# Scaling of the one-hot batches moved from the Scalar engine to the Pool engine, interleaved with the expert gathers

A Trainium2 kernel in raw Bass, reviewed for correctness before it was run.

## The reference

~~~python
import jax, jax.numpy as jnp
from jax import lax
import numpy as np
D_MODEL = 1024
BATCH = 1
SEQ = 512
DEPTH = 1
DEC_BATCH = 8
DEC_SEQ = 16
PAST_LEN = 256
CHUNK = 64
D_A = 512
A_GROUPS = 4
A_GROUP_DIM = D_A // A_GROUPS
GMLP_CHUNK = 128
D_B = 512
B_HEADS = 8
B_HEAD_DIM = D_B // B_HEADS
CONV_WIDTH = 4
LRU_C = 8.0
D_IN = 2 * D_A + 2 * D_B
D_MIX = D_A + D_B
PEER_HEADS = 8
N_KEYS = 128
N_EXPERTS = N_KEYS * N_KEYS
D_KEY = 256
D_HALF = D_KEY // 2
PEER_TOPK = 16
PEER_BLOCK = 128
EPS = 1e-6
kernel_name = "hybrid_gmlp_rglru_peer_stream_step"
def rmsnorm(x, g):
    xf = x.astype(jnp.float32)
    y = xf * lax.rsqrt(jnp.mean(xf * xf, axis=-1, keepdims=True) + EPS) * g.astype(jnp.float32)
    return y.astype(x.dtype)
def gmlp_mix(z, g_v, w_s, b_s):
    u, v = jnp.split(z, 2, axis=-1)
    v = rmsnorm(v, g_v)
    bsz, t, _ = v.shape
    L = min(t, GMLP_CHUNK)
    n = t // L
    vc = v.reshape(bsz, n, L, A_GROUPS, A_GROUP_DIM)
    mask = jnp.tril(jnp.ones((L, L), dtype=w_s.dtype))
    w = w_s[:, :L, :L] * mask
    s = jnp.einsum("gnm,bcmgd->bcngd", w, vc) + jnp.transpose(b_s[:, :L])[None, None, :, :, None]
    return u * s.reshape(bsz, t, D_A), v
def causal_conv(xb, buf, w, b):
    t = xb.shape[1]
    xp = jnp.concatenate([buf.astype(xb.dtype), xb], axis=1)
    y = b + xp[:, 0:t] * w[0]
    for k in range(1, CONV_WIDTH):
        y = y + xp[:, k:k + t] * w[k]
    return y, xp[:, -(CONV_WIDTH - 1):]
def _lin_combine(left, right):
    a1, b1 = left
    a2, b2 = right
    return a1 * a2, a2 * b1 + b2
def rg_lru(xc, h0, w_a, b_a, w_i, b_i, lam):
    bsz, t, _ = xc.shape
    xh = xc.reshape(bsz, t, B_HEADS, B_HEAD_DIM)
    r = jax.nn.sigmoid(jnp.einsum("bthi,hij->bthj", xh, w_a).reshape(bsz, t, D_B) + b_a)
    i = jax.nn.sigmoid(jnp.einsum("bthi,hij->bthj", xh, w_i).reshape(bsz, t, D_B) + b_i)
    log_a = LRU_C * r.astype(jnp.float32) * jax.nn.log_sigmoid(lam.astype(jnp.float32))
    a = jnp.exp(log_a)
    bx = jnp.sqrt(-jnp.expm1(2.0 * log_a)) * (i * xc).astype(jnp.float32)
    a_cum, b_cum = lax.associative_scan(_lin_combine, (a, bx), axis=1)
    h = a_cum * h0.astype(jnp.float32)[:, None, :] + b_cum
    return h.astype(xc.dtype), h[:, -1].astype(h0.dtype)
def peer(h, w_q, k1, k2, u_tab, v_tab):
    bsz, t, d = h.shape
    n = bsz * t
    nb = -(-n // PEER_BLOCK)
    xt = jnp.pad(h.reshape(n, d), ((0, nb * PEER_BLOCK - n), (0, 0))).reshape(nb, PEER_BLOCK, d)
    def block(xb):
        q = (xb @ w_q).reshape(PEER_BLOCK, PEER_HEADS, 2, D_HALF)
        s1 = jnp.einsum("thd,kd->thk", q[:, :, 0], k1).astype(jnp.float32)
        s2 = jnp.einsum("thd,kd->thk", q[:, :, 1], k2).astype(jnp.float32)
        v1, i1 = lax.top_k(s1, PEER_TOPK)
        v2, i2 = lax.top_k(s2, PEER_TOPK)
        cand = (v1[..., :, None] + v2[..., None, :]).reshape(PEER_BLOCK, PEER_HEADS, PEER_TOPK * PEER_TOPK)
        cidx = (i1[..., :, None] * N_KEYS + i2[..., None, :]).reshape(PEER_BLOCK, PEER_HEADS, PEER_TOPK * PEER_TOPK)
        top_s, sel = lax.top_k(cand, PEER_TOPK)
        eidx = jnp.take_along_axis(cidx, sel, axis=-1)
        g = jax.nn.softmax(top_s, axis=-1)
        u = u_tab[eidx]
        act = jax.nn.gelu(jnp.einsum("thkd,td->thk", u, xb).astype(jnp.float32))
        coef = (g * act).astype(xb.dtype)
        return jnp.einsum("thk,thkd->td", coef, v_tab[eidx])
    out = lax.map(block, xt).reshape(nb * PEER_BLOCK, d)[:n]
    return out.reshape(bsz, t, d)
def layer(x, conv_buf, h0, g_mix, w_in, g_v, w_s, b_s, conv_w, conv_b, w_a, b_a, w_i, b_i, lam,
          g_out_a, g_out_b, w_out, g_ffn, w_q, k1, k2, u_tab, v_tab):
    h = rmsnorm(x, g_mix)
    z = h @ w_in
    za = z[..., :2 * D_A]
    xb = z[..., 2 * D_A:2 * D_A + D_B]
    gate = z[..., 2 * D_A + D_B:]
    ya, v_rows = gmlp_mix(jax.nn.gelu(za), g_v, w_s, b_s)
    xc, new_buf = causal_conv(xb, conv_buf, conv_w, conv_b)
    yb, h_last = rg_lru(xc, h0, w_a, b_a, w_i, b_i, lam)
    yb = yb * jax.nn.gelu(gate)
    mix = jnp.concatenate([rmsnorm(ya, g_out_a), rmsnorm(yb, g_out_b)], axis=-1) @ w_out
    x = x + mix
    x = x + peer(rmsnorm(x, g_ffn), w_q, k1, k2, u_tab, v_tab)
    return x, new_buf, h_last, v_rows
def setup_inputs(seed: int = 0) -> dict:
    key = jax.random.key(seed)
    ks = jax.random.split(key, 32)
    f32 = jnp.float32
    nrm = lambda k, shape, s: jax.random.normal(k, shape, f32) * s
    gain = lambda k, shape: 1.0 + 0.01 * jax.random.normal(k, shape, f32)
    a0 = jax.random.uniform(ks[13], (DEPTH, D_B), f32, 0.9, 0.999) ** (1.0 / LRU_C)
    lam = jnp.log(a0) - jnp.log1p(-a0)
    return {
        "x_prompt": jax.random.normal(ks[0], (BATCH, SEQ, D_MODEL), f32),
        "x_sample": jax.random.normal(ks[1], (DEC_BATCH, DEC_SEQ, D_MODEL), f32),
        "state_conv": jax.random.normal(ks[2], (DEPTH, DEC_BATCH, CONV_WIDTH - 1, D_B), f32),
        "state_lru": 0.5 * jax.random.normal(ks[3], (DEPTH, DEC_BATCH, D_B), f32),
        "g_mix": gain(ks[4], (DEPTH, D_MODEL)),
        "w_in": nrm(ks[5], (DEPTH, D_MODEL, D_IN), D_MODEL ** -0.5),
        "g_v": gain(ks[6], (DEPTH, D_A)),
        "w_s": nrm(ks[7], (DEPTH, A_GROUPS, GMLP_CHUNK, GMLP_CHUNK), GMLP_CHUNK ** -0.5),
        "b_s": 1.0 + 0.1 * jax.random.normal(ks[8], (DEPTH, A_GROUPS, GMLP_CHUNK), f32),
        "conv_w": nrm(ks[9], (DEPTH, CONV_WIDTH, D_B), CONV_WIDTH ** -0.5),
        "conv_b": nrm(ks[10], (DEPTH, D_B), 0.02),
        "w_a": nrm(ks[11], (DEPTH, B_HEADS, B_HEAD_DIM, B_HEAD_DIM), B_HEAD_DIM ** -0.5),
        "b_a": nrm(ks[12], (DEPTH, D_B), 0.02),
        "w_i": nrm(ks[14], (DEPTH, B_HEADS, B_HEAD_DIM, B_HEAD_DIM), B_HEAD_DIM ** -0.5),
        "b_i": nrm(ks[15], (DEPTH, D_B), 0.02),
        "lam": lam,
        "g_out_a": gain(ks[16], (DEPTH, D_A)),
        "g_out_b": gain(ks[17], (DEPTH, D_B)),
        "w_out": nrm(ks[18], (DEPTH, D_MIX, D_MODEL), D_MIX ** -0.5),
        "g_ffn": gain(ks[19], (DEPTH, D_MODEL)),
        "w_q": nrm(ks[20], (DEPTH, D_MODEL, PEER_HEADS * D_KEY), D_MODEL ** -0.5),
        "k_sub1": nrm(ks[21], (DEPTH, N_KEYS, D_HALF), D_HALF ** -0.5),
        "k_sub2": nrm(ks[22], (DEPTH, N_KEYS, D_HALF), D_HALF ** -0.5),
        "u_tab": nrm(ks[23], (DEPTH, N_EXPERTS, D_MODEL), D_MODEL ** -0.5),
        "v_tab": nrm(ks[24], (DEPTH, N_EXPERTS, D_MODEL), PEER_HEADS ** -0.5),
        "g_final": gain(ks[25], (D_MODEL,)),
    }
def reference(x_prompt, x_sample, state_conv, state_lru, g_mix, w_in, g_v, w_s, b_s, conv_w, conv_b,
              w_a, b_a, w_i, b_i, lam, g_out_a, g_out_b, w_out, g_ffn, w_q, k_sub1, k_sub2,
              u_tab, v_tab, g_final):
    xp = x_prompt
    xs = x_sample
    conv_p, lru_p, conv_s, lru_s, vrows_s = [], [], [], [], []
    for l in range(DEPTH):
        p = (g_mix[l], w_in[l], g_v[l], w_s[l], b_s[l], conv_w[l], conv_b[l], w_a[l], b_a[l],
             w_i[l], b_i[l], lam[l], g_out_a[l], g_out_b[l], w_out[l], g_ffn[l], w_q[l],
             k_sub1[l], k_sub2[l], u_tab[l], v_tab[l])
        buf0 = jnp.zeros((xp.shape[0], CONV_WIDTH - 1, D_B), xp.dtype)
        h00 = jnp.zeros((xp.shape[0], D_B), xp.dtype)
        xp, cb, hl, _ = layer(xp, buf0, h00, *p)
        conv_p.append(cb)
        lru_p.append(hl)
        xs, cb, hl, vr = layer(xs, state_conv[l], state_lru[l], *p)
        conv_s.append(cb)
        lru_s.append(hl)
        vrows_s.append(vr)
    y_prompt = rmsnorm(xp, g_final)
    y_sample = rmsnorm(xs, g_final)
    new_conv_prompt = jnp.stack(conv_p)
    new_lru_prompt = jnp.stack(lru_p)
    new_conv_sample = jnp.stack(conv_s)
    new_lru_sample = jnp.stack(lru_s)
    new_gmlp_v_sample = jnp.stack(vrows_s)
    return (y_prompt, y_sample, new_conv_prompt, new_lru_prompt, new_conv_sample, new_lru_sample, new_gmlp_v_sample)
_drawn_inputs = setup_inputs
def setup_inputs(seed=0):
    import zlib
    import numpy as np
    out = dict(_drawn_inputs(seed))
    spreads = {}
    factors = {'g_mix': 10.779,
     'g_v': 30.24,
     'b_a': 7.835,
     'b_i': 6.561,
     'g_out_a': 30.649,
     'g_out_b': 31.888,
     'g_ffn': 25.224,
     'g_final': 174.883,
     'conv_b': 3.157}
    for name, (base, spread) in spreads.items():
        noise = np.random.default_rng([zlib.crc32(name.encode()), seed]).standard_normal(out[name].shape)
        drawn = base * np.exp(spread * noise) if base else spread * noise
        out[name] = __import__('jax').numpy.asarray(drawn.astype(out[name].dtype))
    for name, factor in factors.items():
        out[name] = (out[name] * factor).astype(out[name].dtype)
    return out
~~~

## The kernel before

This version passed the check below.

Parts that the change does not touch are left out, as marked.

~~~python
from contextlib import ExitStack
import concourse.bass as bass
from concourse import mybir
F32 = mybir.dt.float32
I32 = mybir.dt.int32
U32 = mybir.dt.uint32
ALU = mybir.AluOpType
ACT = mybir.ActivationFunctionType
AX_X = mybir.AxisListType.X
P = 128
D = 1024
DC = D // P
DH = 512
HC = DH // P
GROUPS = 4
TILES = 5
NB, NT = 8, 16
TAPS = 4
HIST = TAPS - 1
SEGS = NT + HIST
HEADS = 8
TOPK = 16
SLOTS = HEADS * TOPK
PAIRS = SLOTS // 2
RING = 6
DIAGS = 4
PW = 512
WBUFS = 3
EPS = 1e-6
LOWEST = -3.0e38
LRU_C = 8.0
NORMS = 9
FRONTS = [(0,), (1, 2), (3, 4)]
FRONT_OF = {t: f for f, ts in enumerate(FRONTS) for t in ts}
ROUNDS = [4, 8, 8]
ROUND_BASE = [0, 4, 12, 20]
OUT_BASE = [0, 2, 6, 10]
X_PLACE = [0, 1, 2, 3, 0]
IDX_PLACE = [0, 2, 3, 0, 1]
SPARSE = [0, 3, 4]
DENSE = (1, 2)
DTOK = len(DENSE) * P
BLOCKS = 64
VRING = 5
BATCH = 8
BATCHES = DTOK // BATCH
LAST = [0, 3, 1, 2, 4]
BANK = [dict(xb=0, gate=2, r=1, i=3, v=0, u=2, spat=1, ya=3, ssq=3),
# ... lines 49 to 52 left out
STEPS = 33
XB, GATE, VV, UU, OUT0, OUT1, WQ0 = 0, 1, 2, 3, 4, 5, 6
PIECES = 10
PIECE_START = {4: XB, 6: GATE, 10: VV, 13: UU, 20: OUT0, 24: OUT1}
PIECE_END = {5: XB, 7: GATE, 11: VV, 14: UU, 23: OUT0, 25: OUT1}
def rounds_steps(f):
    return 5 * (ROUNDS[f] - 1) + 10
def weave():
# ... lines 61 to 67 left out
    for s in range(SLOTS):
        put.append((s, ("dot", s)))
        put.append((s + 1.01, ("mix", s)))
    for x in range(10, rounds_steps(0)):
# ... lines 72 to 77 left out
    for u in range(DTOK):
        put.append((b + 0.1 + u / 2, ("udot", u)))
    put.append((b + 0.05, ("adopt", 1)))
    put.append((b + SLOTS / 2 + 0.05, ("adopt", 2)))
# ... lines 82 to 93 left out
        put.append((b - 3 + 16 * r + 2.7 * k + 0.07, ("II", 2, x)))
    put.append((b + 0.01, ("prep",)))
    put.append((b + 0.02, ("adopt", 3)))
    s = SLOTS
    for h in range(2):
        for n in range(64):
            put.append((b + 0.1 + n, ("dot", s + n)))
            put.append((b + 1.11 + n, ("mix", s + n)))
        for n in range(BATCHES):
            put.append((b + 1.5 + 1.9 * n, ("fill", h, n)))
        b += 64
        for n in range(64):
            put.append((b + 0.1 + 1.5 * n, ("dot", s + 64 + n)))
            put.append((b + 1.61 + 1.5 * n, ("mix", s + 64 + n)))
        for n in range(BLOCKS):
            put.append((b + 0.7 + 1.5 * n, ("block", h, n)))
        b += 96
        s += SLOTS
        if h == 0:
            put.append((b + 0.0, ("flush", 0)))
            put.append((b + 0.05, ("adopt", 4)))
            put.append((b + 2.02, ("take", 3)))
            put.append((b + 5.02, ("norm", 3)))
    put.append((b + 2.0, ("flush", 1)))
    put.append((b + 2.1, ("take", 4)))
    put.append((b + 2.2, ("norm", 1)))
    put.append((b + 2.3, ("norm", 2)))
    put.append((b + 2.4, ("norm", 4)))
    put.sort(key=lambda e: e[0])
    return order + [item for _, item in put]
ORDER = weave()
def by_vector(s):
    t, k = divmod(s, SLOTS)
    return k % 4 == 2 if t == 0 else k >= SLOTS // 2
WHOLE = len(SPARSE) * SLOTS
ON_PE = [sum(not by_vector(k) for k in range(s + 1)) for s in range(WHOLE)]
ON_DVE = [s + 1 - ON_PE[s] for s in range(WHOLE)]
GATHERS = ([("whole", s) for s in range(SLOTS)] + [("u", u) for u in range(DTOK)]
           + [("whole", s) for s in range(SLOTS, WHOLE)])
def ring_places():
    place, lay, begun, at = {}, {}, {}, 0
    for g in GATHERS:
        n = 2 if g[0] == "whole" else 1
        begun[at] = begun.get(at, 0) + 1
        place[g] = (at, begun[at], lay.get(at + n - 1))
        for h in range(at, at + n):
            lay[h] = g
        at = (at + n) % (2 * RING)
    return place
PLACE = ring_places()
def piece_edges():
    first, done = [], {}
    for item in ORDER:
        if item[0] == "I":
            _, f, p = item
            if p in PIECE_START:
                first.append((f, PIECE_START[p]))
            if p in PIECE_END:
                done[f, PIECE_END[p]] = len(done) + 1
        if item[0] == "II" and item[1] < 2:
            _, f, x = item
            per = ROUNDS[f] // 4
            for r in range(ROUNDS[f]):
                if x == 5 * r and r % per == 0:
                    first.append((f, WQ0 + r // per))
                if x == 5 * r + 1 and r % per == per - 1:
                    done[f, WQ0 + r // per] = len(done) + 1
        if item[0] == "Q":
            _, r, part = item
            if part == 0 and r % 2 == 0:
                first.append((2, WQ0 + r // 2))
            if part == 1 and r % 2 == 1:
                done[2, WQ0 + r // 2] = len(done) + 1
    return first, done
FIRST_USE, DONE_AT = piece_edges()
PARKED = WBUFS + RING // 2
def buffers():
    place, held, fills = {}, {}, [0] * PARKED
    for n, piece in enumerate(FIRST_USE):
        b = n if n < PARKED else min(range(WBUFS), key=lambda k: DONE_AT[held[k]])
        fills[b] += 1
        place[piece] = (b, fills[b], held.get(b))
        held[b] = piece
    return place
BUFFER = buffers()
COLS = {}
# ... lines 180 to 184 left out
NCOLS = _at
class Steps:
    def __init__(self, eng, own, held):
        self.eng, self.own, self.held = eng, own, held
        self.count, self.last = 0, None
    def after(self):
        if self.last is not None:
            self.eng.wait_ge(*self.last)
    def need(self, product):
        self.eng.wait_ge(*product)
        self.eng.sem_inc(self.held, 1)
    def step(self, ins):
        self.count += 1
# ... lines 198 to 204 left out
def hybrid_layer(nc, x_all, cols, conv_state, lru_state, w_in, w_out, w_q, ws_t, w_a, w_i, keys_t, rows, experts,
                 y_all, v_rows, state_sample, state_prompt):
    with ExitStack() as ctx:
        def sb(name, shape, dt=F32):
            return ctx.enter_context(nc.sbuf_tensor(name, [P] + shape, dt))
        def sem(name):
            return ctx.enter_context(nc.semaphore(name))
# ... lines 212 to 224 left out
        tmpB = part(23568, 2048).rearrange("p (j n) -> p j n", j=2)
        cm = part(0, BLOCKS * DTOK).rearrange("p (i t) -> p i t", i=BLOCKS)
        vring = part(16384, VRING * D).rearrange("p (r n) -> p r n", r=VRING)
        hot2 = part(16384, 2048).rearrange("p (b k n) -> p b k n", b=2, k=BATCH)
        hot1 = part(18432, 1024).rearrange("p (b k n) -> p b k n", b=2, k=BATCH)
        qall = part(21520, 4096).rearrange("p (r n) -> p r n", r=HEADS)
        xt = sb("xt", [4, D])
# ... lines 232 to 234 left out
        qT = sb("qT", [3 * DTOK])
        idT = qT[:].rearrange("p (q t) -> p q t", q=3)
        g_ffn = sb("g_ffn", [D])
        g_fin = sb("g_fin", [D])
# ... lines 239 to 278 left out
        cand = pick[:, 0:512].rearrange("p (h k) -> p h k", h=2)
        left = pick[:, 512:1024].rearrange("p (h k) -> p h k", h=2)
        eqm = pick[:].rearrange("p (k a) -> p k a", a=TOPK)
        ws_s = pick[:, 0:GROUPS * P].rearrange("p (g n) -> p g n", g=GROUPS)
        accY = ctx.enter_context(nc.psum_tensor("accY", [P, 2, 512], F32))
        pb = ctx.enter_context(nc.psum_tensor("pb", [P, 4, 512], F32))
        pq = ctx.enter_context(nc.psum_tensor("pq", [P, 512], F32))
        psc = ctx.enter_context(nc.psum_tensor("psc", [P, 512], F32))
# ... lines 287 to 301 left out
        dve_held = sem("dve_held")
        pool_held = sem("pool_held")
        squares = sem("squares")
        h_done = sem("h_done")
# ... lines 306 to 344 left out
        idT_done = sem("idT_done")
        hot_done = sem("hot_done")
        hot_scaled = sem("hot_scaled")
        filled = sem("filled")
        kept = sem("kept")
# ... lines 350 to 422 left out
        def _(sp):
# ... lines 424 to 429 left out
            for n, (f, k) in enumerate(FIRST_USE):
# ... lines 431 to 445 left out
                if (f, k) == (2, VV):
                    load_x(4)
            for n in range(2 * BLOCKS):
                if n < VRING:
                    sp.wait_ge(idT_done, 1)
                    sp.wait_ge(prep_turned, 1)
                if n % BLOCKS < VRING:
                    sp.wait_ge(filled, BATCHES * (n // BLOCKS + 1) if n % VRING < 3 else 1)
                if n >= VRING:
                    sp.wait_ge(blocks, n - VRING + 1)
                sp.dma_start(vring[:, n % VRING], experts[n * P:(n + 1) * P, D:2 * D]).then_inc(v_in[n % VRING], 16)
            sp.wait_ge(v_out, 16)
            sp.wait_ge(st_out, 32)
            for t in range(TILES):
                sp.wait_ge(y_out[t], 16)
        @block.gpsimd
        def _(pool):
            nc.gpsimd.memset(eps[:], EPS).then_inc(eps_set, 1)
            nc.gpsimd.memset(ident[:], 0.0).then_inc(pool_set, 1)
            pool.wait_ge(pool_set, 1)
            nc.gpsimd.affine_select(out=ident[:], in_=ident[:], compare_op=ALU.not_equal, fill=1.0, base=0,
                                    pattern=[[-1, P]], channel_multiplier=1).then_inc(pool_set, 1)
            nc.gpsimd.iota(ids[:, 0:P], [[1, P]], 0, 0).then_inc(pool_set, 1)
            nc.gpsimd.memset(ones[:], 1.0).then_inc(pool_set, 1)
            nc.gpsimd.memset(ws_s, 0.0).then_inc(pool_set, 1)
            nc.gpsimd.memset(wab[:], 0.0).then_inc(pool_set, 1)
            nc.gpsimd.memset(wib[:], 0.0).then_inc(pool_set, 1)
            nc.gpsimd.memset(last_p[:], 0.0).then_inc(pool_set, 1)
            pool.wait_ge(pool_set, 5)
            for b in range(NB):
                pool.dma_start(ws_s[b * NT:(b + 1) * NT, :, b * NT:(b + 1) * NT],
                               ws_t[0:NT, :, 0:NT]).then_inc(ws_in, 16)
            pool.dma_start(g_ffn[:], rows[0:1, 0:D].to_broadcast([P, D])).then_inc(rows_in, 16)
            pool.dma_start(keys[:], keys_t).then_inc(rows_in, 16)
            pool.dma_start(g_fin[:], rows[0:1, D:2 * D].to_broadcast([P, D])).then_inc(rows_in, 16)
            pool.dma_start(ws[:], ws_t).then_inc(wsp_in, 16)
            for spatial, loaded, count in ((ws_s, ws_in, 16 * NB), (ws[:], wsp_in, 16)):
                pool.wait_ge(loaded, count)
                nc.gpsimd.affine_select(out=spatial, in_=spatial, compare_op=ALU.is_ge, fill=0.0, base=0,
                                        pattern=[[0, GROUPS], [1, P]], channel_multiplier=-1).then_inc(pool_set, 1)
            for g in GATHERS:
                kind, s = g
                at, _, lay = PLACE[g]
                t, k = SPARSE[s // SLOTS] if kind == "whole" else DENSE[s // SLOTS], s % SLOTS
                f = FRONT_OF[t]
                per = SLOTS // ROUNDS[f]
                if k % per == 0:
                    pool.wait_ge(idx_ready, ROUND_BASE[f] + k // per + 1)
                    pool.sem_inc(pool_held, 1)
                if lay:
                    freed(pool, lay)
                    pool.sem_inc(pool_held, 1)
                index = bass.IndirectOffsetOnAxis(ap=idc[:, IDX_PLACE[t], k:k + 1], axis=0)
                if kind == "whole":
                    nc.gpsimd.indirect_dma_start(ring[:, at // 2], None, experts, index).then_inc(gat[at], 16)
                else:
                    nc.gpsimd.indirect_dma_start(half(g), None, halves, index).then_inc(gat[at], 16)
        @block.vector
        def _(v):
            st = Steps(v, dve_step, dve_held)
            V = nc.vector
            v.wait_ge(par_in, 16)
            V.tensor_scalar(lt[:, 0], col("lam", 0, HC), -1.0, None, ALU.mult).then_inc(dve_set, 1)
            v.wait_ge(dve_set, 1)
            V.tensor_tensor(lt[:, 1], lt[:, 0], col("lam", 0, HC), ALU.min).then_inc(dve_set, 1)
            v.wait_ge(act_set, 1)
            V.tensor_scalar(lt[:, 3], lt[:, 2], 2.0, None, ALU.add).then_inc(dve_set, 1)
            v.wait_ge(dve_set, 3)
            V.reciprocal(lt[:, 4], lt[:, 3]).then_inc(dve_set, 1)
            v.wait_ge(dve_set, 4)
            V.tensor_tensor(lt[:, 5], lt[:, 4], lt[:, 2], ALU.mult).then_inc(dve_set, 1)
            v.wait_ge(dve_set, 5)
            V.tensor_tensor(lt[:, 3], lt[:, 5], lt[:, 5], ALU.mult).then_inc(dve_set, 1)
            v.wait_ge(dve_set, 6)
            V.tensor_scalar(lt[:, 4], lt[:, 3], 1.0 / 17.0, None, ALU.mult).then_inc(dve_set, 1)
            done = 7
            for k in (15, 13, 11, 9, 7, 5, 3):
                v.wait_ge(dve_set, done)
                V.scalar_tensor_tensor(out=lt[:, 4], in0=lt[:, 4], scalar=1.0 / k, in1=lt[:, 3], op0=ALU.add,
                                       op1=ALU.mult).then_inc(dve_set, 1)
                done += 1
            v.wait_ge(dve_set, done)
            V.scalar_tensor_tensor(out=lt[:, 4], in0=lt[:, 4], scalar=1.0, in1=lt[:, 5], op0=ALU.add,
                                   op1=ALU.mult).then_inc(dve_set, 1)
            V.tensor_scalar(lt[:, 0], col("lam", 0, HC), 0.0, LRU_C, ALU.min, ALU.mult).then_inc(dve_set, 1)
            done += 2
            v.wait_ge(dve_set, done)
            V.scalar_tensor_tensor(out=lamc[:], in0=lt[:, 4], scalar=-2.0 * LRU_C, in1=lt[:, 0], op0=ALU.mult,
                                   op1=ALU.add).then_inc(dve_set, 1)
            v.wait_ge(pool_set, 3)
            V.tensor_copy(iota[:], ids[:, 0:P]).then_inc(dve_set, 1)
            v.wait_ge(dve_set, done + 2)
            conv = [None] * HC
            def front(f, p):
                ts = FRONTS[f]
                nt, w = len(ts), width(f)
                nb = NB if f == 0 else 1
# ... lines 543 to 548 left out
                if p == 3:
                    v.wait_ge(turned, 3 * f + 1)
                    per = 512 // w
                    for b in range(nt, 2 * nt):
                        out = hT[:, b * per:(b + 1) * per, 0:w]
                        g = par[:, b * per:(b + 1) * per].unsqueeze(2).to_broadcast([P, per, w])
                        ins = V.tensor_tensor(out, pb[:, b].rearrange("p (c t) -> p c t", c=per), g, ALU.mult)
                    ins.then_inc(hTv_done, 1)
# ... lines 557 to 642 left out
                for n, at in enumerate((23, 24, 25, 26)):
                    h, j = divmod(n, 2)
                    if p == at and j < nt:
                        v.wait_ge(out_done, OUT_BASE[f] + h * nt + j + 1)
                        c = slice(h * 512, h * 512 + 512)
# ... lines 648 to 690 left out
            def top_eight(t, srcs, outs, idxs, lefts, after):
                o = slice(8 * t, 8 * t + 8)
                made = []
                for e in range(2):
                    st.need(after[e])
                    made.append(st.step(V.max(outs[e][:, o], srcs[e])))
                for e in range(2):
                    st.need(made[e])
                    made[e] = st.step(V.max_index(idxs[e][:, o], outs[e][:, o], srcs[e]))
                if t == 0:
                    for e in range(2):
                        made[e] = st.step(V.match_replace(lefts[e], outs[e][:, o], srcs[e], LOWEST))
                return made
            def best_keys(h):
                srcs = [psc[:, (2 * h + e) * P:(2 * h + e + 1) * P] for e in range(2)]
                lefts = [srow[:, e] for e in range(2)]
                outs, idxs = [vals[:, h, e] for e in range(2)], [idx8[:, h, e] for e in range(2)]
                made = top_eight(0, srcs, outs, idxs, lefts, [st.last, st.last])
                top_eight(1, lefts, outs, idxs, None, made)
            def best_sums():
                st.after()
                made = [st.step(V.tensor_tensor(cand[:, h].rearrange("p (a b) -> p a b", a=TOPK),
                                                vals[:, h, 0].unsqueeze(2).to_broadcast([P, TOPK, TOPK]),
                                                vals[:, h, 1].unsqueeze(1).to_broadcast([P, TOPK, TOPK]), ALU.add))
# ... lines 715 to 749 left out
            def weights(f, r):
# ... lines 751 to 753 left out
                st.step(V.tensor_tensor(by_unit(gc, f, r), gexp[:], gsum[:, 1].unsqueeze(2).to_broadcast(
                    [P, 2, TOPK]), ALU.mult))
            def dot(s):
                g = "whole", s
                if s % SLOTS == 0:
# ... lines 759 to 805 left out
            def one_hot(h, n):
# ... lines 807 to 809 left out
                if h == 1 and n == 0:
                    v.wait_ge(blocks, BLOCKS)
                if k >= 2:
                    v.wait_ge(filled, k - 1)
# ... lines 814 to 816 left out
                V.tensor_tensor(hot1[:, k % 2], iota[:, h * BLOCKS:(h + 1) * BLOCKS].unsqueeze(1).to_broadcast(
                    [P, BATCH, BLOCKS]), idT[:, 0, a].unsqueeze(2).to_broadcast([P, BATCH, BLOCKS]), ALU.is_equal
                                ).then_inc(hot_done, 1)
            def flush(h):
                v.wait_ge(blocks, BLOCKS * (h + 1))
                if h == 1:
                    v.wait_ge(flushed, 2)
# ... lines 824 to 841 left out
            for item in ORDER:
                if item[0] == "I":
                    front(item[1], item[2])
                elif item[0] == "II":
                    retrieve(item[1], item[2])
                elif item[0] == "dot":
                    dot(item[1])
                elif item[0] == "udot":
                    dot_u(item[1])
                elif item[0] == "mix":
                    if by_vector(item[1]):
                        add_v(item[1])
                elif item[0] == "prep":
                    prepare()
                elif item[0] == "fill":
                    one_hot(item[1], item[2])
                elif item[0] == "flush":
# ... lines 859 to 866 left out
        def _(a):
            A = nc.scalar
# ... lines 869 to 871 left out
            for w, sbw in ((w_a, wab), (w_i, wib)):
                for e in range(2):
                    a.dma_start(sbw[64 * e:64 * e + 64, :, 64 * e:64 * e + 64],
                                w.rearrange("(m e) i j -> e i m j", e=2)[e]).then_inc(wab_in, 16)
            a.dma_start(g_v[:], rows[0:1, 2 * D:2 * D + DH].to_broadcast([P, DH])).then_inc(gv_in, 16)
            a.wait_ge(eps_set, 1)
            a.wait_ge(dve_set, 2)
            A.activation(lt[:, 2], lt[:, 1], ACT.Exp).then_inc(act_set, 1)
            def mean_root(f, k, srcs, outs, j, width):
# ... lines 881 to 884 left out
                A.activation(rms[:, j, 0:len(srcs)], ssq[:, j, 0:len(srcs)], ACT.Sqrt, bias=eps[:, 0:1],
                             scale=1.0 / width).then_inc(squares, 1)
            def front(f, p):
                ts = FRONTS[f]
# ... lines 889 to 894 left out
                if p == 1:
                    a.wait_ge(h_done, 2 * f + 1)
                    for j in js:
                        ins = A.activation(tmpA[:, j], xt[:, X_PLACE[ts[j]]], ACT.Copy, scale=rs[:, 0, j:j + 1])
                    ins.then_inc(h_done, 1)
                if p == 3:
# ... lines 901 to 903 left out
                    for c in range(HC):
                        ins = A.activation(hT[:, c, 0:w], pflat[:, c * w:(c + 1) * w], ACT.Copy, scale=par[:, c:c + 1])
                    ins.then_inc(hTa_done, 1)
                if p == 6:
# ... lines 908 to 910 left out
                    if f == 0:
                        xs = xbuf[:, :, 0:NB * SEGS].rearrange("p m (b s) -> p m b s", b=NB)
                        A.activation(xs[:, :, :, 0:HIST],
                                     last_s[:, :, 0:NB * HIST].rearrange("p m (b k) -> p m b k", b=NB), ACT.Copy)
                    for m in range(HC):
                        src = pflat[:, m * w:(m + 1) * w]
                        if f == 0:
                            src = src.rearrange("p (b s) -> p b s", b=NB)
                        ins = A.activation(tap(m, HIST, f), src, ACT.Copy)
                    ins.then_inc(copied, 1)
                    a.wait_ge(copied, f + 1)
                    for m in range(HC):
                        ins = A.activation(xc_of(m, f), tap(m, 0, f), ACT.Identity, bias=col("conv_b", m),
                                           scale=col("conv_w", m * TAPS))
                    ins.then_inc(tapped, 1)
                if p == 8:
# ... lines 927 to 949 left out
                if p == (10 if f == 0 else 13):
                    a.wait_ge(sig_done, 2 * f + 1)
                    for fn, out in ((ACT.Tanh, th(f)), (ACT.Exp, a_t(f))):
                        for m in range(HC):
                            c = slice(m * w, (m + 1) * w)
                            ins = A.activation(out[:, c], r_t(f)[:, c], fn, scale=lamc[:, m:m + 1])
                    ins.then_inc(exps_done, 1)
                    a.wait_ge(exps_done, f + 1)
# ... lines 958 to 963 left out
                if p == 14:
                    a.wait_ge(growth_done, f + 1)
                    A.activation(th(f), th(f), ACT.Sqrt, scale=-1.0).then_inc(root_done, 1)
                if p == 17:
                    a.wait_ge(ya_done, f + 1)
                    mean_root(f, 5, [ya[:, j] for j in js], [pb[:, BANK[f]["spat"] + j] for j in js], 2, DH)
                if p == 18:
# ... lines 971 to 973 left out
                    for c in range(HC):
                        o = 512 * BANK[f]["ya"] + c * w
                        ins = A.activation(vflat[:, c * w:(c + 1) * w], pflat[:, o:o + w], ACT.Copy,
                                           scale=col("g_a", c))
                    ins.then_inc(yaT_done, 1)
                if p == 19:
                    a.wait_ge(yb_done, f + 1)
                    A.activation(r_t(f), th(f), ACT.Square).then_inc(ybsq_done, 1)
                    for m in range(HC):
                        c = slice(m * w, (m + 1) * w)
                        ins = A.activation(xc[:, c], th(f)[:, c], ACT.Copy, scale=col("g_b", m))
                    ins.then_inc(ybT_done, 1)
                if p == 22:
                    a.wait_ge(ssqb_done, f + 1)
                    A.activation(rms[:, 3, 0:nt], pb[:, BANK[f]["ssq"], 0:nt], ACT.Sqrt, bias=eps[:, 0:1], scale=1.0 / DH
                                 ).then_inc(squares, 1)
                if p == 27:
                    a.wait_ge(added, OUT_BASE[f] + 2 * nt)
                    mean_root(f, 8, [xt[:, X_PLACE[t]] for t in ts], [tmpA[:, j] for j in js], 4, D)
                if p == 30:
# ... lines 994 to 997 left out
                    for b in range(nt):
                        ins = A.activation(h2T[:, b * per:(b + 1) * per, 0:w],
                                           pb[:, b].rearrange("p (c t) -> p c t", c=per), ACT.Copy)
                    ins.then_inc(hTa_done, 1)
                if p == 14 and f == 0:
                    a.wait_ge(v_done, 1)
                    a.dma_start(v_rows, vg[:, 0]).then_inc(v_out, 16)
                if p == 23 and f == 0:
                    a.wait_ge(st_ready, 1)
                    a.dma_start(state_sample, last_s[:].rearrange("p m s -> p (m s)")).then_inc(st_out, 16)
                if p == 23 and f == 2:
                    a.wait_ge(st_ready, 3)
                    a.dma_start(state_prompt, last_p[:].rearrange("p m s -> p (m s)")).then_inc(st_out, 16)
            def retrieve(f, x):
                for r in range(ROUNDS[f]):
                    n = ROUND_BASE[f] + r
                    if x == 5 * r + 2 and f < 2:
                        a.wait_ge(q_done, n + 1)
                        if n:
                            a.wait_ge(sc_done, n)
                        A.activation(qT[:, 0:512], pq[:], ACT.Copy).then_inc(qT_done, 1)
                    if x == 5 * r + 8:
                        a.wait_ge(best_done, n + 1)
                        for h in range(2):
                            ins = A.activation(gexp[:, h], best[:, h], ACT.Exp, bias=nmax[:, h:h + 1],
                                               accum_out=gsum[:, 0, h:h + 1])
                        ins.then_inc(soft_done, 1)
            def keep_q(r):
                n = ROUND_BASE[2] + r
                a.wait_ge(q_done, n + 1)
                A.activation(qall[:, r], pq[:], ACT.Copy).then_inc(qT_done, 1)
            def gelu(s):
                a.wait_ge(dots, s + 1)
                e, k = s % 8, s % SLOTS
                A.activation(ge[:, e:e + 1], zt[:, e:e + 1], ACT.Gelu_apprx_tanh).then_inc(egelu, 1)
                a.wait_ge(egelu, s + 1)
                if s >= 8 and by_vector(s - 8):
                    a.wait_ge(vadds, ON_DVE[s - 8])
                A.activation(coef[:, e:e + 1], ge[:, e:e + 1], ACT.Copy,
                             scale=gc[:, IDX_PLACE[SPARSE[s // SLOTS]], k:k + 1]).then_inc(coefs, 1)
                if not by_vector(s):
                    n = ON_PE[s]
                    a.wait_ge(coefs, s + 1)
                    if n > DIAGS:
                        a.wait_ge(vdone, n - DIAGS)
                    A.activation(diag[:, (n - 1) % DIAGS], ident[:], ACT.Copy, scale=coef[:, e:e + 1]
                                 ).then_inc(diags, 1)
            def prepare():
                a.wait_ge(udots, DTOK)
                A.activation(zd[:], zd[:], ACT.Gelu_apprx_tanh).then_inc(zd_done, 1)
                a.wait_ge(prep_turned, 1)
                A.activation(qT[:, 0:512], pb[:, 0], ACT.Copy)
                A.activation(qT[:, 512:768], pb[:, 1, 0:256], ACT.Copy).then_inc(idT_done, 1)
            def scale_hot(h, n):
                k = BATCHES * h + n
                a.wait_ge(hot_done, k + 1)
                for i in range(BATCH):
                    ins = A.activation(hot1[:, k % 2, i], hot1[:, k % 2, i], ACT.Copy,
                                       scale=idT[:, 2, n * BATCH + i:n * BATCH + i + 1])
                ins.then_inc(hot_scaled, 1)
            def keep(h, n):
                k = BATCHES * h + n
                a.wait_ge(filled, k + 1)
                A.activation(cm[:, :, n * BATCH:(n + 1) * BATCH], pb[:, k % 4].rearrange("p (k i) -> p i k", k=BATCH),
                             ACT.Copy).then_inc(kept, 1)
            def square_y(t):
                n = LAST.index(t)
                a.wait_ge(y_taken, n + 1)
                A.activation(junk[:], xt[:, X_PLACE[t]], ACT.Square, accum_out=yrms[:, n, 0:1]).then_inc(y_sq, 1)
                a.wait_ge(y_sq, 2 * n + 1)
                A.activation(yrms[:, n, 1:2], yrms[:, n, 0:1], ACT.Sqrt, bias=eps[:, 0:1], scale=1.0 / D
                             ).then_inc(y_sq, 1)
            def store_y(t):
                a.wait_ge(y_ready, LAST.index(t) + 1)
                a.dma_start(y_all[t * P:(t + 1) * P, :], xt[:, X_PLACE[t]]).then_inc(y_out[t], 16)
            for item in ORDER:
                if item[0] == "I":
                    front(item[1], item[2])
                elif item[0] == "II":
                    retrieve(item[1], item[2])
                elif item[0] == "dot":
                    gelu(item[1])
                elif item[0] == "Q":
                    if item[2] == 2:
                        keep_q(item[1])
                elif item[0] == "prep":
                    prepare()
                elif item[0] == "fill":
                    scale_hot(item[1], item[2])
                    if item[2]:
                        keep(item[1], item[2] - 1)
                    if item[2] == BATCHES - 1:
                        keep(item[1], item[2])
                elif item[0] == "flush":
                    if item[1]:
                        for t in DENSE:
                            square_y(t)
                elif item[0] == "take":
                    square_y(item[1])
                elif item[0] == "norm":
                    store_y(item[1])
        @block.tensor
        def _(t):
            T = nc.tensor
            def piece(f, k):
                b, fill, _ = BUFFER[f, k]
                t.wait_ge(piece_in[b], 16 * fill)
                return piece_place(f, k)
            def turn(src, bank, n, w):
                for c in range(n):
                    for j in range(w // P):
                        o = bank * 512 + c * w + j * P
                        ins = T.transpose(pflat[:, o:o + P], src[:, j, c * P:(c + 1) * P], ident[:])
                return ins
            def by_channel(f, k, bank, half):
                w = width(f)
                wt = piece(f, k)
                for m in (2 * half, 2 * half + 1):
                    o = bank * 512 + m * w
                    for c in range(DC):
                        ins = T.matmul(pflat[:, o:o + w], wt[:, c, m * P:(m + 1) * P], hT[:, c, 0:w], start=c == 0,
                                       stop=c == DC - 1)
                if half:
                    ins.then_inc(piece_done, 1)
            def by_token(f, k, j):
                wt = piece(f, k)
                b = BANK[f]["v" if k == VV else "u"]
                for c in range(DC):
# ... lines 1126 to 1142 left out
            def front(f, p):
# ... lines 1144 to 1157 left out
                for e, at in ((0, 9), (1, 9 if f == 0 else 12)):
                    if p == at:
                        if e and f:
                            t.wait_ge(sig_done, 2 * f + 1)
                        elif not e:
# ... lines 1163 to 1171 left out
                if p == 10:
                    t.wait_ge(gelus, 3 * f + 1)
                if p in (10, 11) and p - 10 < nt:
                    by_token(f, VV, p - 10)
                if p == 13 and f:
                    t.wait_ge(sig_done, 2 * f + 2)
                if p in (13, 14) and p - 13 < nt:
                    by_token(f, UU, p - 13)
                if p == 15:
# ... lines 1181 to 1197 left out
                if p == 21:
# ... lines 1199 to 1206 left out
                    out_b(f, 0, 0)
                if p == 23 and f:
                    out_a(f, 0, 1)
                    t.wait_ge(squares, NORMS * f + 7)
                    out_b(f, 0, 1)
                if p in (24, 25) and p - 24 < nt:
                    j = p - 24
                    if f:
# ... lines 1215 to 1223 left out
            def queries(f, r, first):
# ... lines 1225 to 1227 left out
                n = ROUND_BASE[f] + r
                if r == 0 and first:
                    t.wait_ge(hTa_done, 2 * f + 2)
                    t.wait_ge(hTv_done, 2 * f + 2)
                wt = piece(f, WQ0 + r // heads)
                if n and first:
                    t.wait_ge(qT_done, n)
                for q in range(0, per // 2) if first else range(per // 2, per):
# ... lines 1236 to 1241 left out
            def retrieve(f, x):
                w = width(f)
                for r in range(ROUNDS[f]):
                    n = ROUND_BASE[f] + r
                    if f < 2 and x in (5 * r, 5 * r + 1):
                        queries(f, r, x == 5 * r)
                    if x == 5 * r + 4:
# ... lines 1249 to 1260 left out
            def turn_prepared():
# ... lines 1262 to 1266 left out
                ins.then_inc(prep_turned, 1)
            def fill(h, n):
                k = BATCHES * h + n
                if k == 0:
                    t.wait_ge(idT_done, 1)
                if n == 0 and h == 1:
                    t.wait_ge(flushed, 2)
                t.wait_ge(hot_scaled, k + 1)
                if k >= 4:
                    t.wait_ge(kept, k - 3)
                for i in range(BATCH):
                    ins = T.matmul(pb[:, k % 4, i * BLOCKS:(i + 1) * BLOCKS], hot2[:, k % 2, i], hot1[:, k % 2, i],
                                   start=True, stop=True)
                ins.then_inc(filled, 1)
            def add_block(h, i):
                n = BLOCKS * h + i
                if i == 0:
                    t.wait_ge(kept, BATCHES * (h + 1))
                t.wait_ge(v_in[n % VRING], 16 * (n // VRING + 1))
                for j in range(2):
                    for k in range(2):
                        ins = T.matmul(pb[:, 2 * j + k], cm[:, i, j * P:(j + 1) * P],
                                       vring[:, n % VRING, k * 512:(k + 1) * 512], start=i == 0, stop=i == BLOCKS - 1)
                ins.then_inc(blocks, 1)
            def weigh(s):
# ... lines 1292 to 1320 left out
def kernel(**inputs):
# ... lines 1322 to 1347 left out
    args = [nc.dram_tensor(k, x.shape, mybir.dt.from_np(x.dtype), kind="ExternalInput").ap() for k, x in feed.items()]
    outs = {"y_all": (TILES * P, D), "v_rows": (P, DH), "state_sample": (P, HC * NB * (HIST + 1)),
            "state_prompt": (P, HC * NB * (HIST + 1))}
    args += [nc.dram_tensor(k, s, F32, kind="ExternalOutput").ap() for k, s in outs.items()]
# ... lines 1352 to 1366 left out
~~~

## The change

The dense tiles' coefficient matrices are built from batches of one-hot rows, and each batch of `hot1` must be scaled by its coefficients before the matmul. The change takes this scaling off the Scalar engine, where it cost eight activations per batch, and does it on Pool with one broadcast `tensor_tensor`. Because Pool also issues every gather, a new `POOL_ORDER` derived from `ORDER` places each scaling five gathers after the fill's own place. Pool therefore keeps prefetching rows into the ring while the Vector engine prepares the batch.

~~~diff
--- before.py
+++ after.py
@@ -129,8 +129,21 @@
 ON_PE = [sum(not by_vector(k) for k in range(s + 1)) for s in range(WHOLE)]
 ON_DVE = [s + 1 - ON_PE[s] for s in range(WHOLE)]
 GATHERS = ([("whole", s) for s in range(SLOTS)] + [("u", u) for u in range(DTOK)]
            + [("whole", s) for s in range(SLOTS, WHOLE)])
+def pool_order():
+    made, held = [], []
+    for item in ORDER:
+        if item[0] in ("dot", "udot"):
+            made.append(("whole" if item[0] == "dot" else "u", item[1]))
+            held = [(left - 1, fill) for left, fill in held]
+            while held and held[0][0] <= 0:
+                made.append(held.pop(0)[1])
+        if item[0] == "fill":
+            held.append((5, item))
+    assert [g for g in made if g[0] != "fill"] == GATHERS
+    return made + [fill for _, fill in held]
+POOL_ORDER = pool_order()
 def ring_places():
     place, lay, begun, at = {}, {}, {}, 0
     for g in GATHERS:
         n = 2 if g[0] == "whole" else 1
@@ -482,9 +495,9 @@
             for spatial, loaded, count in ((ws_s, ws_in, 16 * NB), (ws[:], wsp_in, 16)):
                 pool.wait_ge(loaded, count)
                 nc.gpsimd.affine_select(out=spatial, in_=spatial, compare_op=ALU.is_ge, fill=0.0, base=0,
                                         pattern=[[0, GROUPS], [1, P]], channel_multiplier=-1).then_inc(pool_set, 1)
-            for g in GATHERS:
+            def gather(g):
                 kind, s = g
                 at, _, lay = PLACE[g]
                 t, k = SPARSE[s // SLOTS] if kind == "whole" else DENSE[s // SLOTS], s % SLOTS
                 f = FRONT_OF[t]
@@ -499,8 +512,19 @@
                 if kind == "whole":
                     nc.gpsimd.indirect_dma_start(ring[:, at // 2], None, experts, index).then_inc(gat[at], 16)
                 else:
                     nc.gpsimd.indirect_dma_start(half(g), None, halves, index).then_inc(gat[at], 16)
+            def scale_hot(h, n):
+                k = BATCHES * h + n
+                pool.wait_ge(hot_done, k + 1)
+                pool.sem_inc(pool_held, 1)
+                c = idT[:, 2, n * BATCH:(n + 1) * BATCH].unsqueeze(2).to_broadcast([P, BATCH, BLOCKS])
+                nc.gpsimd.tensor_tensor(hot1[:, k % 2], hot1[:, k % 2], c, ALU.mult).then_inc(hot_scaled, 1)
+            for item in POOL_ORDER:
+                if item[0] == "fill":
+                    scale_hot(item[1], item[2])
+                else:
+                    gather(item)
         @block.vector
         def _(v):
             st = Steps(v, dve_step, dve_held)
             V = nc.vector
@@ -1047,15 +1071,8 @@
                 A.activation(zd[:], zd[:], ACT.Gelu_apprx_tanh).then_inc(zd_done, 1)
                 a.wait_ge(prep_turned, 1)
                 A.activation(qT[:, 0:512], pb[:, 0], ACT.Copy)
                 A.activation(qT[:, 512:768], pb[:, 1, 0:256], ACT.Copy).then_inc(idT_done, 1)
-            def scale_hot(h, n):
-                k = BATCHES * h + n
-                a.wait_ge(hot_done, k + 1)
-                for i in range(BATCH):
-                    ins = A.activation(hot1[:, k % 2, i], hot1[:, k % 2, i], ACT.Copy,
-                                       scale=idT[:, 2, n * BATCH + i:n * BATCH + i + 1])
-                ins.then_inc(hot_scaled, 1)
             def keep(h, n):
                 k = BATCHES * h + n
                 a.wait_ge(filled, k + 1)
                 A.activation(cm[:, :, n * BATCH:(n + 1) * BATCH], pb[:, k % 4].rearrange("p (k i) -> p i k", k=BATCH),
@@ -1082,9 +1099,8 @@
                         keep_q(item[1])
                 elif item[0] == "prep":
                     prepare()
                 elif item[0] == "fill":
-                    scale_hot(item[1], item[2])
                     if item[2]:
                         keep(item[1], item[2] - 1)
                     if item[2] == BATCHES - 1:
                         keep(item[1], item[2])
~~~

## The check

The check is the build for the chip, then a run in the instruction-level simulator with its race detector on. The run must end, and the outputs must be finite and agree with the reference within bounds. The ways it can end:

A. it passes
B. a data race: two accesses to the same memory (SBUF, PSUM or DRAM) that nothing orders, a PSUM bank conflict among them
C. a semaphore race: a wait that different increments can meet, or an increment or clear that is not ordered with a wait and can change what the wait sees
D. deadlock or hang: instructions wait on each other for ever, whether the build finds the cycle, the simulator stops, or the run times out
E. NaN or inf turns up in an output or on the way
F. wrong values: finite, but they differ from the reference by more than the check allows
G. a read of memory that was never written or still holds another tile's data, or an access out of bounds
H. the build refuses the kernel: no space, an operand or instruction that the hardware rules do not allow, or a check of the builder such as low-precision accumulation
I. the chip stops the program with an error

## The review, before the run

**Order of the Pool queue against the tensor queue (highest risk).** Pool now does two jobs in one in-order queue. `held.append((5, item))` places a fill's scaling behind the gathers of the next five dots. The loop appends each gather before it pops a due fill, so the fill follows the fifth gather.

The ring holds six whole rows, so the gather of row s waits in `freed(pool, lay)` for row s-6. If d is the last dot before a fill in `ORDER`, Pool must first see row d-1 released. In the fill phase k < 64, so `by_vector` is false for tiles 3 and 4, and row d-1 is released by the tensor engine at `("mix", d-1)`. The tensor engine stops at the fill on `t.wait_ge(hot_scaled, k + 1)`. So mix d-1 must stand before the fill in `ORDER`.

The keys relative to b are:
- dot n: 0.1 + n
- mix n: 1.11 + n, so mix d-1 is at d + 0.11
- fill n: 1.5 + 1.9n

The condition fails when a fill's key lies in [d + 0.1, d + 0.11). That is fraction .1, so n = 4, 14 and 24.

For n = 4 the fill is at b + 9.1, the same as dot 9. With b an integer near 256, both sums round to the same double. The sort is stable and the dots are appended first, so the order is dot 9, fill 4, mix 8 (b + 9.11), dot 10.

Pool's order is then gathers 138 to 142, followed by fill (0, 4):
- Whole row 142 starts at half (8 + 28) % 12 = 0.
- Whole row 136 starts at half (8 + 16) % 12 = 0, so `lay` is row 136, which is mix 8.
- Pool waits at gather 142 for mix 8.
- The tensor engine waits at fill 4 for `hot_scaled` >= 5.
- That increment is behind gather 142 on Pool, and mix 8 is behind fill 4 on the tensor engine.

This is a closed cycle. The old version had none, because the Scalar engine scaled at the fill's own place and needed no gather ahead of dot 9.

The bodies of `freed` and the tensor engine's item loop are not shown. The cycle is avoided only if that loop delays fills or weighs rows before the mix item. Nothing visible suggests either.

**Other fills.** For every other n, mix d-1 comes first. n = 0 has d = 1 and mix 0 at 1.11 against 1.5. n = 5 has d = 10 and mix 9 at 10.11 against 11.0.

**`hot1`.** Vector writes it after `v.wait_ge(filled, k - 1)`. Pool waits `hot_done` >= k + 1 and rescales in place, and the tensor engine waits `hot_scaled` >= k + 1. The two slots alternate correctly.

**`idT`.** Pool has no wait of its own on `idT_done`. Vector reads `idT` to build the batch before it raises `hot_done`, so the ordering carries over, assuming its wait lies in the hidden start of `one_hot`.

**`vring` over `hot1`/`hot2`.** Places 0 to 2 wait for all 32 or 64 fills. The second half's first batch waits `blocks` >= 64. Both chains still cover Pool.

**Counts.** There is one `hot_scaled` increment per fill, 64 in all, as before. `keep` waits `filled`, which now implies Pool's work.

**Pool ordering.** The Trainium skill's "GPSIMD Engine Reference" says consecutive Pool instructions do not synchronise its cores. The scaling is partition-local and its input comes through `hot_done`, so this is safe.

**Operands and numerics.** All three operands are fp32 SBUF views of [128, 8, 64], with no PSUM operand. The product is the same one as before.

**The assert.** Dots 0 to 127, then udots, then dots 128 to 383 match `GATHERS`.

Least trust: the constant 5 in `pool_order` against the ring of six rows.

A 18%, B 3%, C 2%, D 71%, E 1%, F 2%, G 1%, H 2%, I 0%.
Forecast: D.

## The result

The version deadlocked.

~~~text
DeadlockException: Deadlock detected!
simulate(): machine quiescent with 10 timeline(s) still parked — deadlock:
  core 0 I-116: parked on SemWait { wait: SyncWait { sync_type: semaphore, id: 180, ant_name: Some("filled"), wait_mode: sem_ge_imm, wait_value: Some(32), wait_reg: None }, receive_overhead_ns: 0 }
  core 0 I-12977: parked on SemWait { wait: SyncWait { sync_type: semaphore, id: 179, ant_name: Some("hot_scaled"), wait_mode: sem_ge_imm, wait_value: Some(5), wait_reg: None }, receive_overhead_ns: 12 }
  core 0 I-2455: parked on SemWait { wait: SyncWait { sync_type: semaphore, id: 193, ant_name: Some("vdone"), wait_mode: sem_ge_imm, wait_value: Some(105), wait_reg: None }, receive_overhead_ns: 8 }
  core 0 I-6653: parked on SemWait { wait: SyncWait { sync_type: semaphore, id: 180, ant_name: Some("filled"), wait_mode: sem_ge_imm, wait_value: Some(5), wait_reg: None }, receive_overhead_ns: 7 }
  core 0 I-6654: parked on DeviceAcquire { device: Engine { engine: DVE, component: WAIT_STAGE }, role: OTHER, parts: DeviceParts { mask: 65535, mode: 0 } }
  core 0 I-6657: parked on DeviceAcquire { device: Engine { engine: DVE, component: WAIT_STAGE }, role: OTHER, parts: DeviceParts { mask: 65535, mode: 0 } }
  core 0 I-9855: parked on SemWait { wait: SyncWait { sync_type: semaphore, id: 180, ant_name: Some("filled"), wait_mode: sem_ge_imm, wait_value: Some(5), wait_reg: None }, receive_overhead_ns: 8 }
  core 0 I-9857: parked on DeviceAcquire { device: Engine { engine: Activation, component: WAIT_STAGE }, role: OTHER, parts: DeviceParts { mask: 65535, mode: 0 } }
  core 0 I-9859: parked on DeviceAcquire { device: Engine { engine: Activation, component: WAIT_STAGE }, role: OTHER, parts: DeviceParts { mask: 65535, mode: 0 } }
  core 0 I-9861: parked on DeviceAcquire { device: Engine { engine: Activation, component: WAIT_STAGE }, role: OTHER, parts: DeviceParts { mask: 65535, mode: 0 } }
  Core 0: PL waits for PE, PE waits for PL.
  Core 0: PL is stuck at I-2455 (EventSemaphore, just before kernel.py:513): vdone (Sem193) is 104 and must be >= 105. PE I-12988 (Matmult, kernel.py:1318) would add 1, but comes 10 instructions after I-12977, where PE is stuck; 119 more instructions would add to it.
  Core 0: PE is stuck at I-12977 (EventSemaphore, just before kernel.py:1294): hot_scaled (Sem179) is 4 and must be >= 5. PL I-2461 (TensorTensor, kernel.py:521) would add 1, but comes 4 instructions after I-2455, where PL is stuck; 59 more instructions would add to it.
[cut]
~~~

## The repair

A later version passed the same check. Against the failing version:

~~~diff
--- before.py
+++ after.py
@@ -133,19 +133,19 @@
 def pool_order():
     made, held = [], []
     for item in ORDER:
         if item[0] in ("dot", "udot"):
             made.append(("whole" if item[0] == "dot" else "u", item[1]))
             held = [(left - 1, fill) for left, fill in held]
             while held and held[0][0] <= 0:
                 made.append(held.pop(0)[1])
         if item[0] == "fill":
-            held.append((5, item))
+            held.append((3, item))
     assert [g for g in made if g[0] != "fill"] == GATHERS
     return made + [fill for _, fill in held]
 POOL_ORDER = pool_order()
 def ring_places():
     place, lay, begun, at = {}, {}, {}, 0
     for g in GATHERS:
         n = 2 if g[0] == "whole" else 1
         begun[at] = begun.get(at, 0) + 1
         place[g] = (at, begun[at], lay.get(at + n - 1))
~~~

## Why

The fault lies in the constant in `held.append((5, item))`. It puts a Pool scaling behind a gather that cannot start until the tensor engine has gone past the matmul waiting for that scaling.

**Pool's order.** `pool_order` appends each gather and then releases a held fill once its count reaches 0. If d is the last dot before a fill, Pool issues the gathers of d+1 to d+5 and then the scaling. The ring holds six whole rows (`RING = 6`), so the gather of row d+5 reuses the place of row d-1 and must wait for that row's mix.

**Fill (0, 4).**
- In `weave`, the fill has key b + 1.5 + 1.9·4 = b + 9.1.
- Dot 9 has key b + 0.1 + 9 = b + 9.1, and its entry is appended first. On equal keys the stable sort puts it first.
- Mix 8 has key b + 1.11 + 8 = b + 9.11.
- The order is therefore dot 9, fill 4, mix 8. Here d = 9, which is row 137, and Pool issues rows 138 to 142 and then the scaling.

**Ring places.** The 128 whole rows take 256 halves and the 256 half rows take 256 more, which leaves the cursor at half 8. Row 136 lands at (8 + 16) % 12 = 0 and row 142 at (8 + 28) % 12 = 0. So row 142 follows row 136, whose mix is mix 8.

**The tool's numbers.** Tile 0 has 32 of its 128 rows on the Vector engine, so 96 are on the tensor engine. Rows 128 to 136 add nine, and `ON_PE[136]` is 105. That is the value Pool waits for in `vdone`, which stands at 104. The tensor engine's total is 96 + 64 + 64 = 224, so 120 increments are outstanding, matching one plus "119 more". `hot_scaled` stands at 4 and needs 5, the `k + 1` of fill 4.

**The cycle in code order.**
- On the tensor engine the wait I-12977 comes before I-12988, the matmul that would raise `vdone`.
- On Pool the wait I-2455 comes before I-2461, the `tensor_tensor` that would raise `hot_scaled`.
- Each engine waits for the other's later instruction.

The remaining parked engines follow from this. Scalar waits `filled` >= 5 in `keep(0, 4)`. Vector waits for the same value in `one_hot(0, 6)` (`k - 1` = 5). The sync engine waits `filled` >= 32 for its first `vring` load.

**The repair.** It changes one constant, from 5 to 3. Pool now scales fill 4 after the gather of row 140. Row 140 reuses row 134, whose mix 6 has key b + 7.11 and so stands before the fill. For every fill but n = 0 of each `h` (there d = 1, and the place was last held before this phase), with 3 the last gather waits for mix d-3, whose key is b + d - 1.89, and the fill's key is at least b + d + 0.1. The tensor engine reaches that mix first, so this cycle is cured and not hidden. The repaired version passed the same check. By the same sum 4 would also clear this cycle (mix d-2, key b + d - 0.89). A gather can wait for `idx_ready` too, whose place in `ORDER` is partly left out, and 4 is not run.

**What is not settled.** The body of `freed` and the start value of b are in lines left out. The value 105 and the place of the wait confirm that Pool waits at a gather for mix 8 ahead of fill 4's scaling, as the order dot 9, fill 4, mix 8 gives; they do not give b itself. The keys of fills 14 and 24 also end in .1, but the run stopped before them, and whether rounding keeps their keys equal to a dot's is not shown.

## On a chip

Yes, a chip would hang too. Both engines wait on semaphores that only each other's later instructions raise, and the Trainium skill's "Debugging Trainium Hangs" names an unsatisfiable set of semaphore waits as a cause of hangs. That this program hangs on hardware is inferred from the code and that page; it was not run on a chip.

## The review in hindsight

The review was right, both on the letter and on the cycle. The step that decided it was to turn the delay of five gathers and the ring of six rows into one condition, that mix d-1 must come before the fill. It then compared the sort keys: fill 4 at b + 9.1 against mix 8 at b + 9.11. It named row 142, row 136 and `hot_scaled` >= 5. The tool shows exactly that pair: `hot_scaled` must be >= 5, and `vdone` must be >= 105, which is `ON_PE[136]`.

One sentence can be misread. "For every other n, mix d-1 comes first" follows a worked case for n = 4 alone, but the review had listed n = 14 and 24 as failing too; read as every n but those three, it holds. It also gave the float equality of keys for n = 4 only, and the run does not reach the other two.

## What to carry to other kernels

When work is moved onto an engine that also issues prefetches, that engine's queue becomes part of every dependency chain the work feeds. For each moved item, find the last prefetch ahead of it, the ring slot that prefetch reuses, and the consumer that must free the slot. If that consumer and the waiter for the moved item run on one engine, the consumer must come first in that engine's order; if they run on different engines, check that the consumer does not depend on the waiter. Check the prefetch's other waits in the same way. If the order comes from sorted numeric keys, evaluate the keys where they nearly tie: here a gap of 0.01 at one fill was enough to deadlock.
